# A change to a kernel

A Trainium2 kernel in Tile for eight cores. Each change is traced through the code before it is run; then its result is given, and at the end why.

## The inputs

From the reference program:

~~~python
D_MODEL = 1024
BATCH = 1
SEQ = 1024
DEPTH = 1
GRID_W = 64
HG_HEADS = 4
HG_DK = 128
HG_DV = 128
HG_W = HG_HEADS * HG_DK
HG_CHUNK = 64
AT_HEADS = 8
AT_KV_HEADS = 2
AT_GROUP = AT_HEADS // AT_KV_HEADS
AT_HD = 64
AT_W = AT_HEADS * AT_HD
AT_KV_W = AT_KV_HEADS * AT_HD
Q_BLOCK = 128
ROPE_THETA = 10000.0
ROPE_AXIS_DIM = AT_HD // 2
D_FF = 2816
CONV_W = 3
EPS = 1e-6
IN_SIZES = (HG_W, HG_W, HG_W, HG_W, HG_W,
            AT_W, AT_KV_W, AT_KV_W,
            D_MODEL, D_MODEL)
D_IN = int(sum(IN_SIZES))
IN_SPLITS = tuple(int(v) for v in np.cumsum(IN_SIZES)[:-1])
kernel_name = "hybrid_hgrn2_gqa2drope_convffn_encoder"
_first_inputs = setup_float32
_narrow_inputs = setup_float32
~~~

The reference program's inputs, by name, type and shape, before any split over the cores:

~~~text
x: bfloat16 [1, 1024, 1024]
norm1_g: bfloat16 [1, 1024]
w_in: bfloat16 [1, 1024, 5376]
hg_lb_fwd: bfloat16 [2, 512]
hg_lb_bwd: bfloat16 [2, 512]
hg_onorm_g: bfloat16 [1, 128]
q_norm_g: bfloat16 [1, 64]
k_norm_g: bfloat16 [1, 64]
w_branch_a: bfloat16 [1, 512, 1024]
w_branch_b: bfloat16 [1, 512, 1024]
w_out: bfloat16 [1, 1024, 1024]
norm2_g: bfloat16 [1, 1024]
w_up: bfloat16 [1, 1024, 5632]
conv_w: bfloat16 [1, 3, 5632]
conv_b: bfloat16 [1, 5632]
w_down: bfloat16 [1, 2816, 1024]
~~~

## The kernel

This version passes the check below.

~~~python
from contextlib import ExitStack
import ml_dtypes
import numpy as np
import concourse.bass as bass
from concourse import mybir
BF = mybir.dt.bfloat16
FH = mybir.dt.float16
F32 = mybir.dt.float32
U8 = mybir.dt.uint8
AF = mybir.ActivationFunctionType
OP = mybir.AluOpType
AX = mybir.AxisListType
EPS = 1e-6
GROUPS = [list(range(8))]
def input_shard_spec():
    return {}
def _tables():
    bf = ml_dtypes.bfloat16
    eye = np.eye(128, dtype=np.float32)
    perm = np.stack([eye, eye[::-1]]).astype(bf)
    pos = np.arange(1024)
    inv = 10000.0 ** (-np.arange(0, 32, 2, dtype=np.float32) / 32.0)
    trig = []
    for d in range(2):
        t = pos if d == 0 else 1023 - pos
        cols = []
        for p in (t // 64, t % 64):
            ang = p.astype(np.float32)[:, None] * inv[None, :]
            cols.append((np.cos(ang), np.sin(ang)))
        cos = np.concatenate([cols[0][0], cols[0][0], cols[1][0], cols[1][0]], axis=1)
        sin = np.concatenate([-cols[0][1], cols[0][1], -cols[1][1], cols[1][1]], axis=1)
        cs = np.stack([cos, sin], axis=1)
        trig.append(cs.reshape(8, 128, 128).transpose(1, 0, 2).reshape(128, 1024))
    trig = np.stack(trig).astype(np.float16)
    hm = np.ones((8, 130), np.float32)
    hm[0, 0] = 0
    hm[7, 129] = 0
    core = np.concatenate([hm, (np.arange(8) % 2)[:, None].astype(np.float32)], axis=1).astype(bf)
    p = np.arange(128)
    amask = ((p[:, None] <= p[None, :]) & (p[:, None] // 64 == p[None, :] // 64)).astype(np.uint8)
    return perm, trig, core, amask
def kernel(tc, ins, outs):
    nc = tc.nc
    out = outs[0]
    pid = nc.partition_id()
    dirv = pid % 2
    head = pid // 2
    kvh = pid // 4
    perm_np, trig_np, core_np, amask_np = _tables()
    perm_d = nc.inline_tensor(perm_np, "c_perm")
    trig_d = nc.inline_tensor(trig_np, "c_trig")
    core_d = nc.inline_tensor(core_np, "c_core")
    amask_d = nc.inline_tensor(amask_np, "c_amask")
    x = ins["x"][0]
    w_in = ins["w_in"][0]
    w_up = ins["w_up"][0]
    w_down = ins["w_down"][0]
    V, S, G, T, Y = nc.vector, nc.scalar, nc.gpsimd, nc.tensor, nc.sync
    with ExitStack() as es:
        P = es.enter_context(tc.sbuf_pool(name="P", bufs=1))
        W = es.enter_context(tc.sbuf_pool(name="W", bufs=10))
        esP = ExitStack()
        PS = esP.enter_context(tc.psum_pool(name="PS", bufs=1))
        NB = {"s1": 2, "s2": 2, "pv": 1, "b1": 2, "gx": 1}
        def bank(shape, name="pb", tag="b1"):
            return PS.tile(shape, F32, name=name, tag=tag, bufs=NB[tag])
        esA = ExitStack()
        A = esA.enter_context(tc.sbuf_pool(name="A", bufs=1))
        esX = ExitStack()
        X = esX.enter_context(tc.sbuf_pool(name="X", bufs=1))
        perm = P.tile([128, 128], BF, name="perm")
        ident = P.tile([128, 128], BF, name="ident")
        S.dma_start(out=perm[:], in_=perm_d[bass.ds(dirv, 1), :, :].rearrange("a p f -> p (a f)"))
        S.dma_start(out=ident[:], in_=perm_d[0])
        nident = P.tile([128, 128], BF, name="nident")
        xt = [X.tile([128, 1024], BF, name="xt%d" % i) for i in range(8)]
        win = X.tile([128, 8, 576], BF, name="win")
        def xload(i):
            Y.dma_start(out=xt[i][:], in_=x[bass.ds((dirv * (7 - 2 * i) + i) * 128, 128), :])
        def wcols(dst0, off, n):
            Y.dma_start(out=win[:, :, dst0:dst0 + n],
                        in_=w_in[:, bass.ds(off, n)].rearrange("(k p) c -> p k c", p=128))
        for i in range(4):
            xload(i)
        wcols(256, 2560 + pid * 64, 64)
        wcols(320, 3072 + kvh * 64, 64)
        wcols(384, 512 + head * 128, 128)
        wcols(512, 3200 + kvh * 64, 64)
        for i in range(4, 8):
            xload(i)
        wcols(0, 1024 + dirv * 512 + head * 128, 128)
        xo = X.tile([128, 1024], BF, name="xo")
        xh = X.tile([2, 1024], BF, name="xh")
        Y.dma_start(out=xo[:], in_=x[bass.ds(pid * 128, 128), :])
        Y.dma_start(out=xh[0:1, :], in_=x[bass.ds((pid * 128 + 1023) % 1024, 1), :])
        Y.dma_start(out=xh[1:2, :], in_=x[bass.ds((pid * 128 + 128) % 1024, 1), :])
        wcols(128, head * 128, 128)
        vrow = P.tile([128, 3, 128], BF, name="vrow")
        V.memset(vrow[0:32, 0, :], 0.0)
        epsc = P.tile([128, 1], F32, name="epsc")
        V.memset(epsc[:], EPS)
        S.dma_start(out=vrow[0:8, 0, :], in_=ins["norm1_g"][0].rearrange("(r f) -> r f", f=128))
        S.preload_act_table_set("natural_log_exp_and_others")
        G.dma_start(out=vrow[16:18, 0, :], in_=ins["hg_lb_fwd"][:, bass.ds(head * 128, 128)])
        G.dma_start(out=vrow[18:20, 0, :], in_=ins["hg_lb_bwd"][:, bass.ds(head * 128, 128)])
        G.dma_start(out=vrow[20:21, 0, :], in_=ins["hg_onorm_g"][:, :])
        G.dma_start(out=vrow[8:16, 0, :], in_=ins["norm2_g"][0].rearrange("(r f) -> r f", f=128))
        gqk = P.tile([128, 2, 64], BF, name="gqk")
        G.dma_start(out=gqk[:, 0, :], in_=ins["q_norm_g"][0:1, :].to_broadcast([128, 64]))
        G.dma_start(out=gqk[:, 1, :], in_=ins["k_norm_g"][0:1, :].to_broadcast([128, 64]))
        trig = A.tile([128, 8, 2, 64], FH, name="trig")
        G.dma_start(out=trig[:], in_=trig_d[bass.ds(dirv, 1), :, :].rearrange("a p (t c d) -> p (a t) c d", t=8, c=2))
        corec = P.tile([128, 131], BF, name="corec")
        G.dma_start(out=corec[:], in_=core_d[bass.ds(pid, 1), :].to_broadcast([128, 131]))
        amask = P.tile([128, 128], U8, name="amask")
        G.dma_start(out=amask[:], in_=amask_d[:, :])
        G.dma_start(out=vrow[0:44, 1, :], in_=ins["conv_w"][0, 0].rearrange("(r f) -> r f", f=128))
        G.dma_start(out=vrow[44:88, 1, :], in_=ins["conv_w"][0, 1].rearrange("(r f) -> r f", f=128))
        G.dma_start(out=vrow[0:44, 2, :], in_=ins["conv_w"][0, 2].rearrange("(r f) -> r f", f=128))
        G.dma_start(out=vrow[44:88, 2, :], in_=ins["conv_b"][0].rearrange("(r f) -> r f", f=128))
        def wtile():
            return W.tile([128, 4096], BF, name="wt", tag="wt")
        gp = []
        for i in range(5):
            t = wtile()
            tv = t[:].rearrange("p (k c) -> p k c", k=8)
            c0 = (2048, 4352, 4864, 3328, 3840)[i]
            Y.dma_start(out=tv, in_=w_in[:, c0:c0 + 512].rearrange("(k p) c -> p k c", p=128))
            gp.append(tv)
        wa = wtile()[:].rearrange("p (k c) -> p k c", k=4)
        Y.dma_start(out=wa, in_=ins["w_branch_a"][0].rearrange("(k p) c -> p k c", p=128))
        wb = []
        wbv = ins["w_branch_b"][0].rearrange("(j o p) c -> o p j c", o=2, p=64)
        for o in range(2):
            t = wtile()[:].rearrange("p (k c) -> p k c", k=4)
            Y.dma_start(out=t[0:64], in_=wbv[o])
            wb.append(t)
        wo = []
        for o in range(2):
            t = wtile()[:].rearrange("p (k c) -> p k c", k=4)
            Y.dma_start(out=t, in_=ins["w_out"][0][o * 512:(o + 1) * 512, :].rearrange("(k p) c -> p k c", p=128))
            wo.append(t)
        wu, wd = [None] * 11, [None] * 6
        def load_up(i, t):
            t = t.rearrange("p (k g c) -> p k g c", k=8, g=2)
            for g in range(2):
                c0 = g * 2816 + i * 256
                Y.dma_start(out=t[:, :, g, :], in_=w_up[:, c0:c0 + 256].rearrange("(k p) c -> p k c", p=128))
            wu[i] = t
        def load_down(i, t):
            n = 4 if i < 5 else 2
            t = t.rearrange("p (k c) -> p k c", k=4)
            Y.dma_start(out=t[:, 0:n], in_=w_down[i * 512:i * 512 + n * 128, :].rearrange("(k p) c -> p k c", p=128))
            wd[i] = t
        ffn_order = []
        for i in range(6):
            ffn_order += [(load_up, 2 * i)] + ([(load_up, 2 * i + 1)] if i < 5 else []) + [(load_down, i)]
        onesm = P.tile([128, 128], BF, name="onesm")
        G.memset(onesm[:], 1.0 / 1024)
        onesh = P.tile([128, 128], BF, name="onesh")
        G.memset(onesh[:], 1.0 / 128)
        rmask = A.tile([128, 1024], BF, name="rmask")
        G.memset(rmask[:], 1.0)
        G.memset(rmask[:].rearrange("p (n c) -> p n c", c=64)[:, :, 0:1], 0.0)
        def rsqrt(dst, src, scale=1.0):
            S.activation(dst, src, AF.Ln, scale=scale, bias=epsc[:])
            S.activation(dst, dst, AF.Exp, scale=-0.5)
        uT = P.tile([128, 8, 1024], FH, name="uT", tag="uT")
        stat = A.tile([128, 16], F32, name="stat")
        permr = A.tile([128, 8, 128], FH, name="permr")
        vec = P.tile([128, 24], F32, name="vec")
        g1c, g2c, onc = vec[:, 0:8], vec[:, 8:16], vec[:, 20:21]
        corf = P.tile([128, 131], F32, name="corf")
        hmask, dflag = corf[:, 0:130], corf[:, 130:131]
        lbd = P.tile([128, 8], F32, name="lbd")
        lb, omlb, nomlb = lbd[:, 4:5], lbd[:, 5:6], lbd[:, 6:7]
        sg = A.tile([128, 1024], F32, name="sg")
        qh = A.tile([128, 1024], BF, name="qh")
        tok = A.tile([128, 8, 384], FH, name="tok")
        G.memset(tok[:, :, 320:384], 1.0)
        def sq_act(i):
            jk = A.tile([128, 1024], BF, name="jka", tag="ep")
            S.activation(jk[:], xt[i][:], AF.Square, accum_out=stat[:, i:i + 1])
        def sq_dve(i):
            jk = A.tile([128, 1024], BF, name="jkv", tag="en")
            V.scalar_tensor_tensor(out=jk[:], in0=xt[i][:], scalar=1.0, in1=xt[i][:],
                                   op0=OP.mult, op1=OP.mult, accum_out=stat[:, i:i + 1])
        def rs(i, n):
            rsqrt(stat[:, 8 + i:8 + i + n], stat[:, i:i + n], 1.0 / 1024)
            for ii in range(i, i + n):
                V.tensor_scalar(out=permr[:, ii, :], in0=perm[:], scalar1=stat[:, 8 + ii:9 + ii], scalar2=None, op0=OP.mult)
        def tr(hf):
            for k in range(8):
                pt = bank([128, 512], "tps", "s1" if k % 2 else "s2")
                for q in range(4):
                    T.matmul(pt[:, q * 128:(q + 1) * 128], lhsT=xt[hf * 4 + q][:, k * 128:(k + 1) * 128],
                             rhs=permr[:, hf * 4 + q, :], start=True, stop=True)
                dst = uT[:, k, hf * 512:(hf + 1) * 512]
                if k % 2 == 0:
                    S.activation(dst, pt[:], AF.Copy, scale=g1c[:, k:k + 1])
                else:
                    V.tensor_scalar(out=dst, in0=pt[:], scalar1=g1c[:, k:k + 1], scalar2=None, op0=OP.mult)
        def tokproj(i):
            pp = bank([128, 320], "pp")
            for k in range(8):
                T.matmul(pp[:], lhsT=uT[:, k, i * 128:(i + 1) * 128], rhs=win[:, k, 256:576], start=(k == 0), stop=(k == 7))
            S.activation(tok[:, i, 0:320], pp[:], AF.Copy)
        def proj(hf, w0, tag):
            pf = bank([128, 512], "pf", tag)
            for k in range(8):
                T.matmul(pf[:], lhsT=win[:, k, w0:w0 + 128], rhs=uT[:, k, hf * 512:(hf + 1) * 512],
                         start=(k == 0), stop=(k == 7))
            return pf
        with tc.manual_schedule(engines={mybir.EngineType.Activation, mybir.EngineType.DVE, mybir.EngineType.PE}):
            sq_act(0)
            sq_dve(1)
            sq_act(2)
            vps = bank([128, 32], "vps", "gx")
            T.matmul(vps[:, 0:32], lhsT=vrow[0:32, 0, :], rhs=ident[0:32, 0:32], start=True, stop=True)
            sq_dve(3)
            V.tensor_copy(out=vec[:], in_=vps[:, 0:24])
            rs(0, 4)
            tr(0)
            sq_act(4)
            sq_dve(5)
            tokproj(0)
            tokproj(1)
            sq_act(6)
            sq_dve(7)
            rs(4, 4)
            tokproj(2)
            V.tensor_copy(out=corf[:], in_=corec[:])
            V.tensor_sub(out=lbd[:, 0:1], in0=vec[:, 16:17], in1=vec[:, 17:18])
            V.tensor_sub(out=lbd[:, 1:2], in0=vec[:, 18:19], in1=vec[:, 19:20])
            V.tensor_sub(out=lbd[:, 2:3], in0=lbd[:, 1:2], in1=lbd[:, 0:1])
            V.scalar_tensor_tensor(out=lbd[:, 4:5], in0=lbd[:, 2:3], scalar=dflag, in1=lbd[:, 0:1], op0=OP.mult, op1=OP.add)
            V.tensor_scalar(out=lbd[:, 5:6], in0=lbd[:, 4:5], scalar1=-1.0, scalar2=None, op0=OP.mult)
            tr(1)
            tokproj(3)
        def sigmoid_exp(dst, src, tmp, scale=-1.0):
            S.activation(tmp, src, AF.Exp, scale=scale)
            S.activation(tmp, tmp, AF.Ln, bias=1.0)
            S.activation(dst, tmp, AF.Exp, scale=-1.0)
        sigmoid_exp(lbd[:, 4:6], lbd[:, 4:6], lbd[:, 0:2])
        V.tensor_scalar(out=lbd[:, 6:7], in0=lbd[:, 5:6], scalar1=-1.0, scalar2=None, op0=OP.mult)
        gl = A.tile([128, 1024], F32, name="gl", tag="gl")
        for hf in range(2):
            sl = slice(hf * 512, (hf + 1) * 512)
            pf = proj(hf, 0, "gx" if hf else "pv")
            sigmoid_exp(sg[:, sl], pf[:], gl[:, sl])
        xT = P.tile([128, 8, 130], BF, name="xT")
        for q in range(4):
            pt = bank([128, 2, 128], "xtp", "gx")
            for j in range(2):
                k = q * 2 + j
                T.matmul(pt[:, j, :], lhsT=xo[:, k * 128:(k + 1) * 128], rhs=ident[:], start=True, stop=True)
            V.tensor_copy(out=xT[:, q * 2:q * 2 + 2, 1:129], in_=pt[:])
        pt = bank([128, 8, 2], "xhp", "gx")
        for k in range(8):
            T.matmul(pt[:, k, :], lhsT=xh[0:2, k * 128:(k + 1) * 128], rhs=ident[0:2, 0:2], start=True, stop=True)
        V.tensor_copy(out=xT[:, :, 0:130:129], in_=pt[:])
        uO = P.tile([128, 8, 130], FH, name="uO")
        sqo = X.tile([128, 8, 130], BF, name="sqo")
        G.tensor_tensor(out=sqo[:], in0=xT[:], in1=xT[:], op=OP.mult)
        G.tensor_tensor(out=uO[:], in0=xT[:], in1=g1c.unsqueeze(2).to_broadcast([128, 8, 130]), op=OP.mult)
        ps = bank([128, 130], "rpso", "gx")
        for k in range(8):
            T.matmul(ps[:], lhsT=onesm[:], rhs=sqo[:, k, :], start=(k == 0), stop=(k == 7))
        ro = X.tile([128, 130], FH, name="ro")
        rof = X.tile([128, 130], F32, name="rof")
        S.activation(rof[:], ps[:], AF.Ln, bias=epsc[:])
        S.activation(ro[:], rof[:], AF.Exp, scale=-0.5)
        V.tensor_tensor(out=uO[:], in0=uO[:], in1=ro[:].unsqueeze(1).to_broadcast([128, 8, 130]), op=OP.mult)
        for i in range(4, 8):
            tokproj(i)
        pqs = [proj(0, 128, "pv"), proj(1, 128, "s1")]
        vps = bank([128, 176], "vps2", "gx")
        T.matmul(vps[:, 0:88], lhsT=vrow[0:88, 1, :], rhs=ident[0:88, 0:88], start=True, stop=True)
        T.matmul(vps[:, 88:176], lhsT=vrow[0:88, 2, :], rhs=ident[0:88, 0:88], start=True, stop=True)
        cvec = P.tile([128, 176], F32, name="cvec")
        S.activation(cvec[:], vps[:], AF.Copy)
        cwc = [cvec[:, 0:44], cvec[:, 44:88], cvec[:, 88:132]]
        cbc = cvec[:, 132:176]
        cg = A.tile([128, 8, 2, 64], FH, name="cg")
        sgn = A.tile([128, 8, 2, 64], FH, name="sgn")
        for c in range(2):
            G.tensor_tensor(out=cg[:, :, c, :], in0=trig[:, :, 0, :],
                            in1=gqk[:, c:c + 1, :].to_broadcast([128, 8, 64]), op=OP.mult)
            for ax in range(2):
                for hh in range(2):
                    d0 = ax * 32 + hh * 16
                    s0 = ax * 32 + (1 - hh) * 16
                    G.tensor_tensor(out=sgn[:, :, c, d0:d0 + 16], in0=trig[:, :, 1, d0:d0 + 16],
                                    in1=gqk[:, c:c + 1, s0:s0 + 16].to_broadcast([128, 8, 16]), op=OP.mult)
        G.tensor_scalar(out=nident[:], in0=ident[:], scalar1=-1.0, scalar2=None, op0=OP.mult)
        qT = A.tile([65, 1024], FH, name="qT")
        kT = A.tile([65, 1024], FH, name="kT")
        G.memset(kT[64:65, :], 1.0)
        for hf in range(2):
            ts = slice(hf * 4, hf * 4 + 4)
            qk = tok[:, ts, 0:128]
            qsq = A.tile([128, 4, 128], BF, name="qsq", tag="qsq", bufs=2)
            V.tensor_tensor(out=qsq[:], in0=qk, in1=qk, op=OP.mult)
            qms = A.tile([128, 8], F32, name="qms", tag="qms", bufs=2)
            V.tensor_reduce(out=qms[:], in_=qsq[:].rearrange("p t (c d) -> p (t c) d", d=64), axis=AX.X, op=OP.add)
            rsqrt(qms[:], qms[:], 1.0 / 64)
            qm2 = qms[:].rearrange("p (t c) -> p t c", c=2)
            V.tensor_scalar(out=qm2[:, :, 0:1], in0=qm2[:, :, 0:1], scalar1=0.125, scalar2=None, op0=OP.mult)
            qn = A.tile([128, 4, 128], FH, name="qn", tag="qn", bufs=2)
            V.tensor_tensor(out=qn[:].rearrange("p t (c d) -> p t c d", d=64),
                            in0=qk.rearrange("p t (c d) -> p t c d", d=64),
                            in1=qm2.unsqueeze(3).to_broadcast([128, 4, 2, 64]), op=OP.mult)
            r1 = A.tile([128, 4, 128], FH, name="r1", tag="r1", bufs=2)
            V.tensor_tensor(out=r1[:], in0=qn[:], in1=cg[:, ts].rearrange("p t c d -> p t (c d)"), op=OP.mult)
            r2 = A.tile([128, 4, 128], FH, name="r2", tag="qsq", bufs=2)
            qn5 = qn[:].rearrange("p t (x h d) -> p (t x) h d", h=2, d=16)
            r25 = r2[:].rearrange("p t (x h d) -> p (t x) h d", h=2, d=16)
            sg5 = sgn[:, ts].rearrange("p t c (x h d) -> p (t c x) h d", h=2, d=16)
            for hh in range(2):
                V.tensor_tensor(out=r25[:, :, hh, :], in0=qn5[:, :, 1 - hh, :], in1=sg5[:, :, hh, :], op=OP.mult)
            qr = A.tile([128, 4, 128], FH, name="qr", tag="qn", bufs=2)
            V.tensor_tensor(out=qr[:], in0=r1[:], in1=r2[:], op=OP.add)
            for c, dstt in ((1, kT), (0, qT)):
                pt = bank([64, 512], "qkp", "s1" if c else "s2")
                for j in range(4):
                    T.matmul(pt[:, j * 128:(j + 1) * 128], lhsT=qr[:, j, c * 64:(c + 1) * 64], rhs=ident[:],
                             start=True, stop=True)
                S.activation(dstt[0:64, hf * 512:(hf + 1) * 512], pt[:], AF.Copy)
        S.activation(gl[:], sg[:], AF.Ln, scale=omlb, bias=lb)
        kk = A.tile([128, 1024], BF, name="kk")
        G.tensor_scalar(out=kk[:], in0=sg[:], scalar1=nomlb, scalar2=omlb, op0=OP.mult, op1=OP.add)
        bc = A.tile([128, 1024], F32, name="bc")
        V.tensor_tensor_scan(out=bc[:], data0=rmask[:], data1=gl[:], initial=0.0, op0=OP.mult, op1=OP.add)
        b3 = bc[:].rearrange("p (n c) -> p n c", c=64)
        bm = A.tile([128, 16, 64], F32, name="bm", tag="gl")
        V.tensor_tensor(out=bm[:], in0=b3, in1=b3[:, :, 31:32].to_broadcast([128, 16, 64]), op=OP.subtract)
        al = A.tile([128, 16], F32, name="al")
        V.tensor_tensor(out=al[:, 0:15].unsqueeze(2), in0=bm[:, 0:15, 63:64], in1=b3[:, 1:16, 31:32], op=OP.add)
        S.activation(al[:, 0:15], al[:, 0:15], AF.Exp)
        ep = A.tile([128, 1024], BF, name="ep", tag="ep")
        en = A.tile([128, 1024], BF, name="en", tag="en")
        bmf = bm[:].rearrange("p n c -> p (n c)")
        S.activation(en[:], bmf, AF.Exp, scale=-1.0)
        kd = A.tile([128, 1024], BF, name="kd")
        V.tensor_tensor(out=kd[:], in0=kk[:], in1=en[:], op=OP.mult)
        for hf in range(2):
            sl = slice(hf * 512, (hf + 1) * 512)
            sq_ = A.tile([128, 512], F32, name="sq_", tag="ep" if hf else "sq_")
            sigmoid_exp(sq_[:], pqs[hf][:], sq_[:])
            V.tensor_tensor(out=qh[:, sl], in0=pqs[hf][:], in1=sq_[:], op=OP.mult)
        S.activation(ep[:], bmf, AF.Exp)
        qd = A.tile([128, 1024], BF, name="qd")
        G.tensor_tensor(out=qd[:], in0=qh[:], in1=ep[:], op=OP.mult)
        esX.close()
        PT = esA.enter_context(tc.sbuf_pool(name="PT", bufs=1))
        graw = P.tile([128, 20, 130], BF, name="graw")
        gsig = P.tile([128, 20, 130], BF, name="gsig")
        og = P.tile([128, 4, 130], BF, name="og")
        SIG0 = 7
        def gate_units():
            n = 0
            for i in range(5):
                for c2 in range(2):
                    pg = bank([128, 2, 130], "pg", "gx" if n % 2 == 0 or 4 <= n < SIG0 else "pv")
                    for j in range(2):
                        c = c2 * 2 + j
                        for k in range(8):
                            T.matmul(pg[:, j, :], lhsT=gp[i][:, k, c * 128:(c + 1) * 128], rhs=uO[:, k, :],
                                     start=(k == 0), stop=(k == 7))
                    g0 = (0, 12, 16, 4, 8)[i] + c2 * 2
                    if n < SIG0:
                        S.activation(graw[:, g0:g0 + 2, :], pg[:], AF.Copy)
                    else:
                        S.activation(gsig[:, g0:g0 + 2, :], pg[:], AF.Sigmoid)
                    n += 1
                    yield
        units = gate_units()
        def fill():
            next(units, None)
        nmx = PT.tile([128, 2, 8], F32, name="nmx")
        nmb = PT.tile([128, 8], FH, name="nmb")
        aT = PT.tile([64, 1026], BF, name="aT")
        G.memset(aT[:, 0:1026:1025], 0.0)
        rden = PT.tile([64, 1024], F32, name="rden")
        def smax(i, hf):
            ps = bank([128, 512], "smax", "s1")
            T.matmul(ps[:], lhsT=qT[0:64, i * 128:(i + 1) * 128],
                     rhs=kT[0:64, hf * 512:(hf + 1) * 512], start=True, stop=True)
            V.tensor_reduce(out=nmx[:, hf, i:i + 1], in_=ps[:], axis=AX.X, op=OP.max)
        def putmax(hq):
            ts = slice(hq * 4, hq * 4 + 4)
            V.tensor_tensor(out=nmb[:, ts], in0=nmx[:, 0, ts], in1=nmx[:, 1, ts], op=OP.max)
            pm = bank([128, 512], "pm", "s2")
            for j in range(4):
                i = hq * 4 + j
                T.matmul(pm[64:65, j * 128:(j + 1) * 128], lhsT=nmb[:, i:i + 1], rhs=nident[:], start=True, stop=True)
            S.activation(qT[64:65, hq * 512:(hq + 1) * 512], pm[64:65, :], AF.Copy)
        def sexp(hq, kt):
            ps = bank([128, 512], "sexp", "s2")
            T.matmul(ps[:], lhsT=kT[:, kt * 128:(kt + 1) * 128], rhs=qT[:, hq * 512:(hq + 1) * 512], start=True, stop=True)
            pe = PT.tile([128, 512], FH, name="pe", tag="pe", bufs=6)
            S.activation(pe[:], ps[:], AF.Exp)
            return pe
        def pvmm(pv, kt, pe):
            T.matmul(pv[:], lhsT=tok[:, kt, 256:384], rhs=pe[:], start=(kt == 0), stop=(kt == 7))
        def attdiv(hq, pv):
            sl = slice(hq * 512, (hq + 1) * 512)
            S.activation(rden[:, sl], pv[64:128, :], AF.Ln)
            e = S.activation(rden[:, sl], rden[:, sl], AF.Exp, scale=-1.0)
            V.tensor_tensor(out=aT[:, 1 + hq * 512:1 + (hq + 1) * 512], in0=pv[0:64, :], in1=rden[:, sl], op=OP.mult)
            return e.ins
        kdT = PT.tile([128, 8, 128], BF, name="kdT")
        asb = PT.tile([128, 8, 128], BF, name="asb")
        tn = PT.tile([128, 16, 128], BF, name="tn")
        oT = PT.tile([128, 1026], BF, name="oT")
        G.memset(asb[:], 0.0)
        G.memset(oT[:, 0:1026:1025], 0.0)
        def kdt(q):
            pt = bank([128, 4, 128], "kdp")
            for j in range(4):
                i = q * 4 + j
                T.matmul(pt[:, j, :], lhsT=kd[:, i * 128:(i + 1) * 128], rhs=ident[:], start=True, stop=True)
            S.activation(kdT[:, q * 4:q * 4 + 4, :], pt[:], AF.Copy)
        def intra(q):
            pa = bank([128, 4, 128], "pa")
            for j in range(4):
                sl = slice((q * 4 + j) * 128, (q * 4 + j + 1) * 128)
                T.matmul(pa[:, j, :], lhsT=kd[:, sl], rhs=qd[:, sl], start=True, stop=True)
            V.copy_predicated(out=asb[:, q * 4:q * 4 + 4, :], mask=amask[:].unsqueeze(1).to_broadcast([128, 4, 128]), data=pa[:])
        pu = {}
        def umm(q):
            for o in range(2):
                pu[q, o] = bank([128, 4, 128], "pu%d" % o)
            for j in range(8):
                n = q * 8 + j
                if n < 15:
                    hp = (n % 2) * 64
                    T.matmul(pu[q, n % 2][:, j // 2, :], lhsT=kdT[hp:hp + 64, n // 2, :], rhs=tok[hp:hp + 64, n // 2, 128:256],
                             start=True, stop=True)
        wsts = []
        def state(n):
            wst = PT.tile([128, 128], F32, name="wst", tag="wst", bufs=5)
            src = pu[n // 8, n % 2][:, (n % 8) // 2, :]
            if n == 0:
                V.tensor_copy(out=wst[:], in_=src)
            else:
                V.scalar_tensor_tensor(out=wst[:], in0=wsts[-1][:], scalar=al[:, n - 1:n], in1=src,
                                       op0=OP.mult, op1=OP.add)
            if n % 2:
                G.tensor_scalar(out=tn[:, n + 1, :], in0=wst[:], scalar1=al[:, n:n + 1], scalar2=None, op0=OP.mult)
            else:
                S.activation(tn[:, n + 1, :], wst[:], AF.Copy, scale=al[:, n:n + 1])
            wsts.append(wst)
        def omm(hf):
            po = bank([128, 512], "po")
            for j in range(4):
                i = hf * 4 + j
                T.matmul(po[:, j * 128:(j + 1) * 128], lhsT=tok[:, i, 128:256], rhs=asb[:, i, :],
                         start=(j == 0), stop=False, skip_group_check=True)
            for j in range(8):
                n = hf * 8 + j
                if n:
                    T.matmul(po[:, j * 64:(j + 1) * 64], lhsT=tn[:, n, :], rhs=qd[:, n * 64:(n + 1) * 64],
                             start=False, stop=(j == 7), skip_group_check=True)
            S.activation(oT[:, 1 + hf * 512:1 + (hf + 1) * 512], po[:], AF.Copy)
        snd = P.tile([128, 8, 130], BF, name="snd")
        recv = P.tile([128, 8, 130], BF, name="recv")
        sndb = P.tile([64, 8, 130], BF, name="sndb")
        recvb = P.tile([64, 8, 130], BF, name="recvb")
        def put(sn, src, i, eng):
            slot = dirv * (7 - 2 * i) + i
            eng.tensor_copy(out=sn[:, bass.ds(slot, 1), :], in_=src[:, i * 128:i * 128 + 130].unsqueeze(1))
        with tc.manual_schedule(engines={mybir.EngineType.PE, mybir.EngineType.DVE}):
            kdt(0)
            kdt(1)
            fill()
            fill()
            for i in range(4):
                smax(i, 0)
                smax(i, 1)
                if i < 3:
                    fill()
            putmax(0)
            intra(0)
            intra(1)
            umm(0)
            pv = bank([128, 512], "pv0", "pv")
            pes = []
            for kt in range(8):
                pes.append(sexp(0, kt))
                smax(4 + kt // 2, kt % 2)
                if kt:
                    pvmm(pv, kt - 1, pes[kt - 1])
                if kt >= 4:
                    state(kt - 4)
            putmax(1)
            for n in range(4, 8):
                state(n)
            pvmm(pv, 7, pes[7])
            umm(1)
            attdiv(0, pv)
            for n in range(8, 15):
                state(n)
            for i in range(3):
                put(sndb, aT, i, V)
            pv = bank([128, 512], "pv1", "pv")
            pes = []
            for kt in range(8):
                pes.append(sexp(1, kt))
                if kt:
                    pvmm(pv, kt - 1, pes[kt - 1])
                if kt in (2, 4):
                    fill()
            omm(0)
            pvmm(pv, 7, pes[7])
            omm(1)
            last_exp = attdiv(1, pv)
            for i in range(3, 8):
                put(sndb, aT, i, V)
        for i in range(8):
            put(snd, oT, i, G)
        for sn, rc in ((snd, recv), (sndb, recvb)):
            with tc.collective(replica_groups=GROUPS, shared_outs=[rc[:]], sems=1) as cc:
                (rsem,) = cc.sems
                inc = cc.remote_dma_broadcast_einops(rc[:], sn[:], remote_sem=rsem, rearrange="R p S f -> S p R f")
                cc.wait_inc(rsem, inc, acquire=[rc[:]])
        with tc.issue_after(last_exp), tc.manual_schedule(engines={mybir.EngineType.Activation}):
            S.activation(gsig[:, 0:6, :], graw[:, 0:6, :], AF.Sigmoid)
            S.activation(gsig[:, 12:20, :], graw[:, 12:20, :], AF.Sigmoid)
            for _ in units:
                pass
            S.preload_act_table_set("natural_log_exp_and_others")
        esA.close()
        esP.close()
        PS = es.enter_context(tc.psum_pool(name="PB", bufs=1))
        NB = {"b1": 5, "gx": 1, "pd": 2}
        ut2 = P.tile([128, 2, 4096], BF, name="ut2", tag="uT")
        W2 = es.enter_context(tc.sbuf_pool(name="W2", bufs=5))
        gate_dma = P.tile([64, 8], BF, name="gate_dma")
        with tc.manual_schedule(engines={mybir.EngineType.SP}):
            for i, (ld, a) in enumerate(ffn_order):
                if i == 6:
                    Y.dma_start(out=gate_dma[:], in_=recvb[:, :, 0])
                if i < 2:
                    ld(a, ut2[:, i, :])
                elif 7 <= i < 12:
                    ld(a, W2.tile([128, 4096], BF, name="wt2", tag="wt2")[:])
                else:
                    ld(a, wtile()[:])
        B = es.enter_context(tc.sbuf_pool(name="B", bufs=1))
        with tc.manual_schedule(engines={mybir.EngineType.Activation}):
            oh = B.tile([128, 4, 130], BF, name="oh")
            rv = recv[:].rearrange("p (h d) f -> p h d f", d=2)
            V.tensor_tensor(out=oh[:], in0=rv[:, :, 0, 0:130], in1=rv[:, :, 1, 129::-1], op=OP.add)
            V.scalar_tensor_tensor(out=og[:], in0=graw[:, 0:4, :], scalar=onc, in1=gsig[:, 0:4, :], op0=OP.mult, op1=OP.mult)
            sga, sgb = gsig[:, 4:12, :], gsig[:, 12:20, :]
            osq = B.tile([128, 4, 130], BF, name="osq")
            S.activation(osq[:], oh[:], AF.Square)
            ors = B.tile([128, 4, 130], F32, name="ors")
            oa = B.tile([128, 4, 130], BF, name="oa")
            for q in range(2):
                ps = bank([128, 2, 130], "ops")
                T.matmul(ps[:], lhsT=onesh[:], rhs=osq[:, q * 2:q * 2 + 2, :], start=True, stop=True)
                rsqrt(ors[:, q * 2:q * 2 + 2, :], ps[:])
            ohg = B.tile([128, 4, 130], BF, name="ohg")
            V.tensor_tensor(out=ohg[:], in0=oh[:], in1=og[:], op=OP.mult)
            V.tensor_tensor(out=oa[:], in0=ohg[:], in1=ors[:], op=OP.mult)
            mT = B.tile([128, 8, 130], BF, name="mT")
            tbs = []
            for c2 in range(4):
                pb_ = bank([128, 2, 130], "yb")
                for j in range(2):
                    c = c2 * 2 + j
                    for s in range(8):
                        rhs = recvb[:, s, :] if s % 2 == 0 else recvb[:, s, 129::-1]
                        T.matmul(pb_[:, j, :], lhsT=wb[s % 2][0:64, s // 2, c * 128:(c + 1) * 128], rhs=rhs,
                                 start=(s == 0), stop=(s == 7))
                tb = B.tile([128, 2, 130], F32, name="tb", tag="tb", bufs=4)
                V.tensor_tensor(out=tb[:], in0=pb_[:], in1=sgb[:, c2 * 2:c2 * 2 + 2, :], op=OP.mult)
                tbs.append(tb)
            for c2 in range(4):
                pa_ = bank([128, 2, 130], "ya")
                for j in range(2):
                    c = c2 * 2 + j
                    for k in range(4):
                        T.matmul(pa_[:, j, :], lhsT=wa[:, k, c * 128:(c + 1) * 128], rhs=oa[:, k, :],
                                 start=(k == 0), stop=(k == 3))
                ta = B.tile([128, 2, 130], F32, name="ta", tag="ta", bufs=2)
                V.tensor_tensor(out=ta[:], in0=pa_[:], in1=sga[:, c2 * 2:c2 * 2 + 2, :], op=OP.mult)
                V.tensor_tensor(out=mT[:, c2 * 2:c2 * 2 + 2, :], in0=ta[:], in1=tbs[c2][:], op=OP.add)
            x2 = B.tile([128, 8, 130], F32, name="x2")
            x2b = B.tile([128, 8, 128], BF, name="x2b")
            hn = B.tile([128, 8, 130], FH, name="hn")
            sq2 = B.tile([128, 8, 130], BF, name="sq2")
            rp = bank([128, 130], "rp", "gx")
            for c2 in range(4):
                ps = bank([128, 2, 130], "wo")
                for j in range(2):
                    c = c2 * 2 + j
                    for k in range(8):
                        T.matmul(ps[:, j, :], lhsT=wo[k // 4][:, k % 4, c * 128:(c + 1) * 128], rhs=mT[:, k, :],
                                 start=(k == 0), stop=(k == 7))
                cs = slice(c2 * 2, c2 * 2 + 2)
                V.tensor_tensor(out=x2[:, cs, :], in0=ps[:], in1=xT[:, cs, :], op=OP.add)
                S.activation(sq2[:, cs, :], x2[:, cs, :], AF.Square)
                G.tensor_tensor(out=hn[:, cs, :], in0=x2[:, cs, :], in1=g2c[:, cs].unsqueeze(2).to_broadcast([128, 2, 130]), op=OP.mult)
                G.tensor_copy(out=x2b[:, cs, :], in_=x2[:, cs, 1:129])
            for k in range(8):
                T.matmul(rp[:], lhsT=onesm[:], rhs=sq2[:, k, :], start=(k == 0), stop=(k == 7))
            rf = B.tile([128, 130], F32, name="rf")
            rsqrt(rf[:], rp[:])
            rh = B.tile([128, 130], FH, name="rh")
            V.tensor_tensor(out=rh[:], in0=rf[:], in1=hmask, op=OP.mult)
            for q in range(2):
                V.tensor_tensor(out=hn[:, q * 4:q * 4 + 4, :], in0=hn[:, q * 4:q * 4 + 4, :],
                                in1=rh[:].unsqueeze(1).to_broadcast([128, 4, 130]), op=OP.mult)
            S.preload_act_table_set("silu_and_others")
        hh_ = B.tile([128, 22, 128], BF, name="hh")
        def down(j, hf):
            T.matmul(pd[hf][:], lhsT=hh_[:, j, :], rhs=wd[j // 4][:, j % 4, hf * 512:(hf + 1) * 512],
                     start=False, stop=(j == 21), skip_group_check=True)
        pd = [bank([128, 512], "pd%d" % hf, "pd") for hf in range(2)]
        for hf in range(2):
            for c in range(4):
                T.matmul(pd[hf][:, c * 128:(c + 1) * 128], lhsT=x2b[:, hf * 4 + c, :], rhs=ident[:],
                         start=(c == 0), stop=False, skip_group_check=True)
        for j in range(22):
            ps = bank([128, 2, 130], "up")
            for g in range(2):
                for k in range(8):
                    T.matmul(ps[:, g, :], lhsT=wu[j // 2][:, k, g, (j % 2) * 128:(j % 2) * 128 + 128], rhs=hn[:, k, :],
                             start=(k == 0), stop=(k == 7))
            cv = []
            for g in range(2):
                ct = g * 22 + j
                c0 = B.tile([128, 128], F32, name="c0", tag="c0", bufs=4)
                S.activation(c0[:], ps[:, g, 0:128], AF.Identity, scale=cwc[0][:, ct:ct + 1], bias=cbc[:, ct:ct + 1])
                c1 = B.tile([128, 128], F32, name="c1", tag="c1", bufs=4)
                V.scalar_tensor_tensor(out=c1[:], in0=ps[:, g, 1:129], scalar=cwc[1][:, ct:ct + 1], in1=c0[:],
                                       op0=OP.mult, op1=OP.add)
                c2 = B.tile([128, 128], F32, name="c2", tag="c2", bufs=4)
                V.scalar_tensor_tensor(out=c2[:], in0=ps[:, g, 2:130], scalar=cwc[2][:, ct:ct + 1], in1=c1[:],
                                       op0=OP.mult, op1=OP.add)
                cv.append(c2)
            sl_ = B.tile([128, 128], F32, name="sl_", tag="sl_", bufs=3)
            S.activation(sl_[:], cv[1][:], AF.Silu)
            G.tensor_tensor(out=hh_[:, j, :], in0=cv[0][:], in1=sl_[:], op=OP.mult)
            down(j, 0)
        osb = B.tile([128, 2, 512], BF, name="osb")
        everyt = P.tile([128, 2, 8, 512], BF, name="every", tag="uT")
        everyh = [everyt[:, hf] for hf in range(2)]
        outv = out[0].rearrange("(r p) f -> p r f", p=128)
        for hf in range(2):
            if hf == 1:
                for j in range(22):
                    down(j, 1)
            if hf == 0:
                S.activation(osb[:, 0, :], pd[0][:], AF.Copy)
            else:
                V.tensor_copy(out=osb[:, 1, :], in_=pd[1][:])
            eh = everyh[hf]
            with tc.collective(replica_groups=GROUPS, shared_outs=[eh], sems=1) as cc:
                (rs,) = cc.sems
                inc = cc.remote_dma_broadcast_einops(eh, osb[:, hf, :], remote_sem=rs, repeat="R p f -> S p R f")
                cc.wait_inc(rs, inc, acquire=[eh])
            Y.dma_start(out=outv[:, :, hf * 512:(hf + 1) * 512], in_=eh)
~~~

## The check

Each version is built for the chip and then run in the instruction-level simulator with its race detector on. The run must end, and the outputs must be finite and agree with the reference within bounds. A version can fail by a data race, a semaphore race, a deadlock, NaN or inf, wrong values, a read of memory that it has not written, or a refusal by the build. The simulator fills memory that was never written with NaN and refuses most reads of bytes that still belong to an earlier tile. Tile gives a tile its slot at its first write; tiles of one tag take their slots in the order in which the code first writes them, while other ready work may be reordered; a deadlock over slots is found when the kernel is built.

## Change 1, to the kernel above

~~~diff
--- before.py
+++ after.py
@@ -129,12 +129,8 @@
             gp.append(tv)
         wa = wtile()[:].rearrange("p (k c) -> p k c", k=4)
         Y.dma_start(out=wa, in_=ins["w_branch_a"][0].rearrange("(k p) c -> p k c", p=128))
-        wb = []
-        wbv = ins["w_branch_b"][0].rearrange("(j o p) c -> o p j c", o=2, p=64)
-        for o in range(2):
-            t = wtile()[:].rearrange("p (k c) -> p k c", k=4)
-            Y.dma_start(out=t[0:64], in_=wbv[o])
-            wb.append(t)
+        wb = wtile()[:].rearrange("p (k c) -> p k c", k=4)
+        Y.dma_start(out=wb, in_=ins["w_branch_b"][0].rearrange("(k p) c -> p k c", p=128))
         wo = []
         for o in range(2):
             t = wtile()[:].rearrange("p (k c) -> p k c", k=4)
@@ -293,8 +289,10 @@
                     G.tensor_tensor(out=sgn[:, :, c, d0:d0 + 16], in0=trig[:, :, 1, d0:d0 + 16],
                                     in1=gqk[:, c:c + 1, s0:s0 + 16].to_broadcast([128, 8, 16]), op=OP.mult)
         G.tensor_scalar(out=nident[:], in0=ident[:], scalar1=-1.0, scalar2=None, op0=OP.mult)
-        qT = A.tile([65, 1024], FH, name="qT")
-        kT = A.tile([65, 1024], FH, name="kT")
+        qT = A.tile([128, 1024], FH, name="qT")
+        kT = A.tile([128, 1024], FH, name="kT")
+        G.memset(qT[64:128, :], 0.0)
+        G.memset(kT[64:128, :], 0.0)
         G.memset(kT[64:65, :], 1.0)
         for hf in range(2):
             ts = slice(hf * 4, hf * 4 + 4)
@@ -356,12 +354,12 @@
         graw = P.tile([128, 20, 130], BF, name="graw")
         gsig = P.tile([128, 20, 130], BF, name="gsig")
         og = P.tile([128, 4, 130], BF, name="og")
-        SIG0 = 7
+        SIG0 = 8
         def gate_units():
             n = 0
             for i in range(5):
                 for c2 in range(2):
-                    pg = bank([128, 2, 130], "pg", "gx" if n % 2 == 0 or 4 <= n < SIG0 else "pv")
+                    pg = bank([128, 2, 130], "pg", ("gx", "pv", "gx", "pv", "gx", "pv", "gx", "gx", "b1", "gx")[n])
                     for j in range(2):
                         c = c2 * 2 + j
                         for k in range(8):
@@ -384,8 +382,8 @@
         rden = PT.tile([64, 1024], F32, name="rden")
         def smax(i, hf):
             ps = bank([128, 512], "smax", "s1")
-            T.matmul(ps[:], lhsT=qT[0:64, i * 128:(i + 1) * 128],
-                     rhs=kT[0:64, hf * 512:(hf + 1) * 512], start=True, stop=True)
+            T.matmul(ps[:], lhsT=qT[:, i * 128:(i + 1) * 128],
+                     rhs=kT[:, hf * 512:(hf + 1) * 512], start=True, stop=True)
             V.tensor_reduce(out=nmx[:, hf, i:i + 1], in_=ps[:], axis=AX.X, op=OP.max)
         def putmax(hq):
             ts = slice(hq * 4, hq * 4 + 4)
@@ -481,6 +479,7 @@
                 if i < 3:
                     fill()
             putmax(0)
+            fill()
             intra(0)
             intra(1)
             umm(0)
@@ -525,7 +524,7 @@
                 inc = cc.remote_dma_broadcast_einops(rc[:], sn[:], remote_sem=rsem, rearrange="R p S f -> S p R f")
                 cc.wait_inc(rsem, inc, acquire=[rc[:]])
         with tc.issue_after(last_exp), tc.manual_schedule(engines={mybir.EngineType.Activation}):
-            S.activation(gsig[:, 0:6, :], graw[:, 0:6, :], AF.Sigmoid)
+            S.activation(gsig[:, 0:8, :], graw[:, 0:8, :], AF.Sigmoid)
             S.activation(gsig[:, 12:20, :], graw[:, 12:20, :], AF.Sigmoid)
             for _ in units:
                 pass
@@ -539,11 +538,11 @@
         gate_dma = P.tile([64, 8], BF, name="gate_dma")
         with tc.manual_schedule(engines={mybir.EngineType.SP}):
             for i, (ld, a) in enumerate(ffn_order):
-                if i == 6:
+                if i == 7:
                     Y.dma_start(out=gate_dma[:], in_=recvb[:, :, 0])
                 if i < 2:
                     ld(a, ut2[:, i, :])
-                elif 7 <= i < 12:
+                elif 8 <= i < 13:
                     ld(a, W2.tile([128, 4096], BF, name="wt2", tag="wt2")[:])
                 else:
                     ld(a, wtile()[:])
@@ -566,15 +565,18 @@
             V.tensor_tensor(out=ohg[:], in0=oh[:], in1=og[:], op=OP.mult)
             V.tensor_tensor(out=oa[:], in0=ohg[:], in1=ors[:], op=OP.mult)
             mT = B.tile([128, 8, 130], BF, name="mT")
+            rb = B.tile([128, 4, 130], BF, name="rb")
+            rbv = recvb[:].rearrange("p (h d) f -> p h d f", d=2)
+            S.activation(rb[0:64, :, :], rbv[:, :, 0, :], AF.Copy)
+            V.tensor_copy(out=rb[64:128, :, :], in_=rbv[:, :, 1, 129::-1])
             tbs = []
             for c2 in range(4):
                 pb_ = bank([128, 2, 130], "yb")
                 for j in range(2):
                     c = c2 * 2 + j
-                    for s in range(8):
-                        rhs = recvb[:, s, :] if s % 2 == 0 else recvb[:, s, 129::-1]
-                        T.matmul(pb_[:, j, :], lhsT=wb[s % 2][0:64, s // 2, c * 128:(c + 1) * 128], rhs=rhs,
-                                 start=(s == 0), stop=(s == 7))
+                    for k in range(4):
+                        T.matmul(pb_[:, j, :], lhsT=wb[:, k, c * 128:(c + 1) * 128], rhs=rb[:, k, :],
+                                 start=(k == 0), stop=(k == 3))
                 tb = B.tile([128, 2, 130], F32, name="tb", tag="tb", bufs=4)
                 V.tensor_tensor(out=tb[:], in0=pb_[:], in1=sgb[:, c2 * 2:c2 * 2 + 2, :], op=OP.mult)
                 tbs.append(tb)
~~~

### Trace

1. Hunks in order.
 - `wb`: two half-filled `wtile()` tiles become one 128-row tile; tag `wt` (10 slots) has one user fewer.
 - `qT`, `kT`: 65 to 128 partitions, with new memsets of rows 64 to 127.
 - Gate units: `SIG0` 7 to 8, and a literal tuple of PSUM tags (`gx`, `pv`, `b1`).
 - `smax`: contraction over all 128 rows instead of 64.
 - A new `fill()` after `putmax(0)`.
 - Late sigmoid over `0:8` instead of `0:6`.
 - FFN loads: gate at `i == 7`, W2 window `8 <= i < 13`.
 - New tile `rb` (B pool), filled by ACT and DVE from `recvb`; branch-b matmul over 4 steps of K=128.

2. `wb` layout. The old view `(j o p)` with o=2, p=64 puts row j·128+o·64+p in `wb[o][p, j]`. The new `(k p)` with p=128 puts row k·128+p' in `wb[p', k]`. So k=j and p'=o·64+p. The DMA writes all 128 partitions and 4×1024 columns, the full 4096-element tile. The layout agrees if `rb` stacks even slots on rows 0 to 63 and odd slots on 64 to 127, which step 9 tests.

3. Slots of `wt`. Users before the FFN: 5 `gp`, 1 `wa`, 1 `wb`, 2 `wo`, which makes 9 of 10. `ffn_order` has 5·3+2 = 17 entries, i = 0 to 16.
 - i=0,1 go to `ut2`.
 - i=2 takes the tenth slot with no release needed.
 - i=3 to 7 need five releases, supplied by `gp[0]` to `gp[4]`.
 - i=8 to 12 are five W2 tiles for `bufs=5`.
 - i=13 to 16 need four releases: `wa`, `wb`, `wo[0]`, `wo[1]`.
 Does any load wait on a release that waits on that load? The readers of the `gp` tiles are gate matmuls, and those of `wa`, `wb`, `wo` are the yb, ya and wo matmuls; none reads a `wu` or `wd`. No cycle.

4. Gate DMA at `i == 7`. It sits on SP ahead of the load that takes the fifth `gp` release, as it did at i=6 with one slot fewer free. It waits for the `recvb` collective, which needs `sndb` from `put`, and hence attention. Attention reads nothing loaded by i≥7. The shift by one matches the count in step 3.

5. `qT` and `kT` contents. `G.memset(qT[64:128, :], 0.0)` and `G.memset(kT[64:128, :], 0.0)` cover the added rows; `kT[64:65]` is then set to 1. The last two are both Pool writes to partition 64, owned by one Q7 core, and Tile orders the overlap as WAW. Rows 0 to 63 are written by the `AF.Copy` evacuations for both `hf`. Every row read has a writer. Per-partition bytes remain 2048 each, so the A pool does not grow.

6. `smax` now includes row 64, where `kT` is 1. Could it add the negated maximum to the score?
 - First trips, i=0 to 3: these read `qT` columns 0 to 511 before `putmax(0)` writes row 64 there; row 64 is 0 and contributes 0.
 - Middle, i=4 in the kt=0 trip: it reads columns 512 to 639. `putmax(0)` wrote only columns 0 to 511, so row 64 is still 0.
 - Last, i=7 at kt=7, hf=1: columns 896 to 1023, before `putmax(1)`.
 PE is manually scheduled, and the ACT write of row 64 is held behind the earlier readers by Tile's WAR tracking. The maxima are unchanged.
 For `sexp`, rows 65 to 127 add 0·0 and row 64 adds the negated maximum once, as intended. Both operands remain FH.

7. Gate sequence. `fill()` calls:
 - two up front: n=0,1;
 - three in the smax loop: n=2,3,4;
 - the new one: n=5;
 - kt=2 and kt=4 of the second pass: n=6,7;
 - remainder: n=8,9.
 `SIG0 = 8` sends n=0 to 7 to `graw`. With `g0` starts 0,2,12,14,16,18,4,6, the written `graw` ranges are 0:8 and 12:20, exactly the two late sigmoids. n=8,9 write `gsig` 8:12 directly. All 20 rows of `gsig` get written, and `og` reads only `graw[0:4]`.

8. PSUM tags.
 - `pv` (1 slot) sees n=1, 3, 5, then `pv0`. `pv0` is first written by `pvmm` at kt=1, on PE after n=5's matmuls; it waits for ACT's copy of n=5. Does that copy depend on later PE work? It depends only on n=5's own matmuls, and ACT is not manually ordered in that section. No cycle.
 - `gx` (1 slot) sees n=0,2,4,6,7,9; each waits for its predecessor's ACT evacuation. n=6 at kt=2 needs n=4's copy, long available. n=9 may start early on PE, but no later `gx` user in `PS` waits behind it.
 - n=8 takes `b1` (2 slots). Its predecessors include `kdt`, `intra`, `umm` and the two `po` tiles; first-write order puts it after the second `po`. It then needs only the first `po` released by its `oT` copy. Could n=8's late sigmoid, issued after `last_exp`, block that? The sigmoid comes after the slot grant, and the `po` copies depend on PE and its operands such as `tn`, not on that sigmoid. No cycle.
 A unit's size is 2·130·4 = 1040 bytes, within one 2 KiB bank. Two groups share that bank, but the second `start` comes once the first has completed, and the Trainium skill's PSUM page says clearing touches bits and leaves data.

9. `rb`. `recvb` is [64,8,130]; `(h d)` with d=2 gives s=2h+d. ACT writes `rb[0:64]` from even slots; DVE writes `rb[64:128]` from odd slots reversed, `129::-1` giving 130 elements. The old loop read even s straight and odd s reversed against `wb[s % 2][.., s // 2]`; with k=s//2 this matches step 2. Both halves are written before the K=128 matmul, on RAW edges Tile sees, and both dtypes are BF.

10. Legality. The DVE copy reads partitions 0 to 63 and writes 64 to 127: dim 0 steps one row on each side, with a single SBUF input. The VectorE page's hang condition needs an A with two SBUF tensor inputs in different quadrants, so this copy is not an A; at most it is held. As a B it could matter only behind an A. Nearby DVE operands `oh`, `og`, `ohg`, `ors` and `tb` all start at partition 0, so none is an A. `attdiv` takes one input from PSUM.

11. ACT order. ACT is manual here: the `rb` copy follows the two `rsqrt` pairs and precedes the `sq2` squares. It waits for the `recvb` collective. That collective needs `sndb`, ready before this block, and other cores doing the same. The matmuls for `ors` do not need `rb`. No cycle.

12. SBUF space in the last phase, per partition. P sums to 44,374 bytes; W is 10·8192 = 81,920; W2 is 5·8192 = 40,960. B was 41,068 and gains 1040 for `rb`, making 42,108. The total is 209,362. The limit is about 208 KiB, leaving about 3,500 bytes. Rounding each tile up to 32 bytes adds about 366 (138 in P, 228 in B), for 209,728, leaving about 3,100. It fits.

13. Weighing. The riskiest new access is row 64 in `smax`. It closes on `G.memset(qT[64:128, :], 0.0)` together with `putmax(1)` coming after the last `smax`. The SBUF margin is the tightest resource, and the retagged banks show no wait cycle. No fault was found, so the forecast is that this version passes.

Verdict before the run: it passes the check (chance of passing: 88 in 100).

### Result

The version passed the check.

## Why change 1 passed

A near version deadlocked:

~~~text
concourse.bass_interp.DeadlockException: Deadlock detected!
Tile pg_994 (needed by I-995, InstMatmult from kernel.py::366) is waiting for a slot of tag 'pv' of pool 'PS' (bufs=1); all of that tag's slots are held by pv1_951.
Tile wt_1150 (needed by I-1151, InstDMACopy from kernel.py::144) is waiting for a slot of tag 'wt' (without tag= or offset=, a tile's tag is its name) of pool 'W' (bufs=10); all of that tag's slots are held by wt_1140, wt_1142, wt_1145, wt_1148, wt_178, wt_180, wt_182, wt_184, wt_186, wt_188.
If the tiles on a line above must be live at the same time, raise bufs= for their tag or give some of them another tag.
[cut]
~~~

From that version to this one:

~~~diff
--- before.py
+++ after.py
@@ -355,10 +355,10 @@
         gsig = P.tile([128, 20, 130], BF, name="gsig")
         og = P.tile([128, 4, 130], BF, name="og")
-        SIG0 = 7
+        SIG0 = 8
         def gate_units():
             n = 0
             for i in range(5):
                 for c2 in range(2):
-                    pg = bank([128, 2, 130], "pg", "gx" if n % 2 == 0 or 4 <= n < SIG0 else "pv")
+                    pg = bank([128, 2, 130], "pg", ("gx", "pv", "gx", "pv", "gx", "pv", "gx", "gx", "b1", "gx")[n])
                     for j in range(2):
                         c = c2 * 2 + j
@@ -525,5 +525,5 @@
                 cc.wait_inc(rsem, inc, acquire=[rc[:]])
         with tc.issue_after(last_exp), tc.manual_schedule(engines={mybir.EngineType.Activation}):
-            S.activation(gsig[:, 0:6, :], graw[:, 0:6, :], AF.Sigmoid)
+            S.activation(gsig[:, 0:8, :], graw[:, 0:8, :], AF.Sigmoid)
             S.activation(gsig[:, 12:20, :], graw[:, 12:20, :], AF.Sigmoid)
             for _ in units:
~~~

The case turns on the single `pv` bank. `pv1` is first written by `pvmm` at kt=1 of the second pass and is freed only after `attdiv(1, pv)`. PE follows code order there.

There are eight `fill()` calls: two, three, the one after `putmax(0)`, and two at `if kt in (2, 4)`. The kt=4 call is therefore n=7. At that point `pvmm` has issued key tiles 0 to 3; tiles 4 to 7 follow.

Under the near version's rule, `"gx" if n % 2 == 0 or 4 <= n < SIG0 else "pv"` with `SIG0 = 7`, n=7 gets `pv`. Its matmul waits for `pv1`, whose last matmuls and readers stand behind it. The message names this: `pg_994` waits for `pv`, held by `pv1_951`. The build refused, so no program existed.

The `wt_1150` line is likely a consequence. Four FFN loads hold slots, and the next needs a release that unit 7, a reader of `gp[3]`, withholds.

Here the tuple gives n=7 `gx`, which needs only n=6's `AF.Copy` evacuation. n=5 takes `pv` before `pv0`. The earlier passing kernel used the old rule safely: its seven calls ended at n=6, and n=7 ran after `attdiv(1, pv)`. The rule comes from the code and the message: a slot cannot be awaited ahead, on an ordered engine, of the work that frees it.

On a chip. No chip run of this version is shown, and a pass in the simulator leaves that open.

The trace in hindsight. The forecast was right. Steps 7 and 8 decide it: the trip count puts n=7 at kt=4, and step 8 places it in `gx`.

Step 8 leaves a gap: its `pv` list stops at "then `pv0`", so it never sets the kt=4 call against the live `pv1`, the hold that broke the near version. Step 13 instead calls row 64 in `smax` the riskiest access; that closes, but is not where the near version broke.

The SBUF sum recounts to 209,362 bytes, 209,728 after rounding. The pass settles that the build accepts the space and the slot order, and that the values agree in the simulator.

To carry over. When a `fill()` call is added to a manually ordered PE section, recount which unit each later call reaches and check that its one-slot PSUM tag is not held by an accumulator whose remaining matmuls come after that call.
